# A change to a kernel

A Trainium2 kernel in Tile. Each change is traced through the code before it is run; then its result is given, and at the end why.

## The inputs

From the reference program:

~~~python
D_MODEL = 1024
BATCH = 1
SEQ = 256
DEPTH = 2
CHUNK = 64
Q_BLOCK = 128
N_A_LAYERS = DEPTH // 2
N_B_LAYERS = DEPTH - N_A_LAYERS
DIFF_HEADS = 8
DIFF_HEAD_DIM = D_MODEL // (2 * DIFF_HEADS)
DIFF_V_DIM = 2 * DIFF_HEAD_DIM
SB_HEADS = 16
SB_HEAD_DIM = D_MODEL // SB_HEADS
PEER_HEADS = 8
PEER_N_KEYS = 128
PEER_N_EXPERTS = PEER_N_KEYS * PEER_N_KEYS
PEER_TOPK = 16
PEER_QUERY_DIM = 128
PEER_HALF = PEER_QUERY_DIM // 2
PEER_TOKEN_BLOCK = 128
ROPE_THETA = 10000.0
LN_EPS = 1e-5
RMS_EPS = 1e-5
DEEPNORM_ALPHA = (2.0 * DEPTH) ** 0.25
DEEPNORM_BETA = (8.0 * DEPTH) ** -0.25
DEPTH_2 = 1
N_HEADS = 8
HEAD_DIM = D_MODEL // N_HEADS
ATTN_WIDTH = N_HEADS * HEAD_DIM
ROT_DIM = HEAD_DIM // 4
ROPE_THETA_2 = 500000.0
MOBA_BLOCK = 256
MOBA_TOPK = 3
Q_CHUNK = 32
LRU_WIDTH = D_MODEL
LRU_BLOCKS = 4
LRU_BLOCK_WIDTH = LRU_WIDTH // LRU_BLOCKS
CONV_WIDTH = 4
LRU_C = 8.0
D_FF = 4 * D_MODEL
NORM_EPS = 1e-6
MASK_VALUE = -1e30
_drawn_inputs = setup_inputs
def setup_inputs(seed=0):
    out = dict(first_inputs(seed))
    for name, value in second_inputs(seed + 1).items():
        if name != "x":
            out[name + "_2"] = value
    return out
def setup_inputs(seed=0):
    import zlib
    import numpy as np
    out = dict(_drawn_inputs(seed))
    spreads = {}
    factors = {'subln_g_a': 3.643, 'conv_b_2': 2.686, 'b_rg_a_2': 49.081, 'b_rg_i_2': 23.731}
    for name, (base, spread) in spreads.items():
        noise = np.random.default_rng([zlib.crc32(name.encode()), seed]).standard_normal(out[name].shape)
        drawn = base * np.exp(spread * noise) if base else spread * noise
        out[name] = jnp.asarray(drawn.astype(out[name].dtype))
    for name, factor in factors.items():
        out[name] = (out[name] * factor).astype(out[name].dtype)
    return out
~~~

## The kernel

This version passes the check below. Parts that the changes do not touch are left out, as marked.

~~~python
import math
from contextlib import ExitStack
import numpy as np
import concourse.bass as bass
import concourse.tile as tile
from concourse import mybir
F32 = mybir.dt.float32
F32R = mybir.dt.float32r
F16 = mybir.dt.float16
U16 = mybir.dt.uint16
I32 = mybir.dt.int32
AF = mybir.ActivationFunctionType
ALU = mybir.AluOpType
AX = mybir.AxisListType
P = 128
D = 1024
T = 256
NB = 2
KD = D // P
ALPHA = (2.0 * 2) ** 0.25
NEG = -1e30
LOWEST = -3.4028234663852886e38
GSCALE = 2.0 ** 14
PQ_EVERY = 6
PARTS = 3
DEFER = 6
ROUTE_US = 1.45
GSPLIT = 112
class Stream:
    def __init__(self, nc, raw, parts, srcs, ahead, split_ahead):
        self.nc, self.raw, self.parts, self.srcs = nc, raw, parts, srcs
        self.ahead, self.split_ahead = ahead, split_ahead
        self.loaded, self.cut, self.used = [], [], 0
        self.own = {}
    def load(self, upto):
        while len(self.loaded) < min(upto, len(self.srcs)):
            i = len(self.loaded)
            t = self.raw.tile([P, 1024], F32, tag="raw", name=f"raw{i}")
            self.nc.sync.dma_start(t, self.srcs[i])
            self.loaded.append(t)
    def split(self, upto, oldest):
        while len(self.cut) < min(upto, len(self.srcs)):
            i = len(self.cut)
            if i in self.own:
                pool, n = self.own[i], f"d{i}"
            else:
                if sum(j not in self.own for j in range(oldest, i + 1)) > PARTS:
                    return
                pool, n = self.parts, ""
            self.load(i + 1)
            raw = self.loaded[i]
            hi = pool.tile([P, 1024], F32R, tag="hi" + n, name=f"hi{i}")
            lo = pool.tile([P, 1024], F32R, tag="lo" + n, name=f"lo{i}")
            self.nc.scalar.copy(hi, raw)
            self.nc.vector.tensor_sub(lo, raw, hi)
            self.loaded[i] = None
            self.cut.append((hi, lo))
    def next(self, held=0):
        i = self.used
        self.used += 1
        self.load(i + 1 + self.ahead)
        self.split(i + 1 + self.split_ahead, i - held)
        got = self.cut[i]
        self.cut[i] = None
        return got
    def keep(self, first, count, pool):
        for i in range(self.used + first, self.used + first + count):
            assert i >= len(self.cut)
            self.own[i] = pool
class Background:
    def __init__(self):
        self.live, self.owed, self.taken = [], {}, 0
    def add(self, gen):
        self.live.append(gen)
    def two_banks(self):
        while self.taken == 2:
            yield
        self.taken += 1
    def tick(self, budget=0.0):
        self.taken = 0
        for g in list(self.live):
            spent = self.owed.pop(g, 0.0)
            while spent < budget or budget == 0.0:
                try:
                    cost = next(g)
                except StopIteration:
                    self.live.remove(g)
                    break
                if cost is None or budget == 0.0:
                    spent = budget
                    break
                spent += cost
            if g in self.live:
                self.owed[g] = spent - budget
    def drain(self):
        while self.live:
            self.tick()
class Kernel:
    def __init__(self, tc, ctx, a):
        self.tc, self.ctx, self.a = tc, ctx, a
        self.nc = tc.nc
        self.bg = Background()
        self.const = ctx.enter_context(tc.tile_pool(name="const", bufs=1))
        self.psp = ctx.enter_context(tc.tile_pool(name="psp", bufs=1, space=bass.MemoryType.PSUM))
        self.dram = ctx.enter_context(tc.tile_pool(name="dram", bufs=1, space=bass.MemoryType.DRAM))
        raw = ctx.enter_context(tc.tile_pool(name="raw", bufs=3))
        parts = ctx.enter_context(tc.tile_pool(name="parts", bufs=PARTS))
        self.st = Stream(self.nc, raw, parts, self.plan(), 2, 2)
        self.n = 0
        c = self.const
        self.xh = c.tile([P, KD, T], F32R, tag="xh", name="xh")
        self.xl = c.tile([P, KD, T], F32R, tag="xl", name="xl")
        self.ident = c.tile([P, P], F32, tag="ident", name="ident")
        self.nc.sync.dma_start(self.ident, a["c_ident"])
    def ps(self, tag):
        self.n += 1
        return self.psp.tile([P, 512], F32, tag=tag, name=f"ps_{tag}{self.n}", bufs={"acc": 4, "h": 2, "m": 2}[tag])
    def mm3(self, out, lh, ll, rh, rl, start, stop):
        mm = self.nc.tensor.matmul
        mm(out, lh, rh, start=start, stop=False)
        mm(out, lh, rl, start=False, stop=False)
        mm(out, ll, rh, start=False, stop=stop)
    def part(self, hi, lo, src):
        self.nc.scalar.copy(hi, src)
        self.nc.vector.tensor_sub(lo, src, hi)
    def proj_t(self, xh, xl):
        hi, lo = self.st.next()
        hi = hi.rearrange("p (k n) -> p k n", k=KD)
        lo = lo.rearrange("p (k n) -> p k n", k=KD)
        o = self.ps("h")[:, :T]
        for k in range(KD):
            self.mm3(o, hi[:, k], lo[:, k], xh[:, k], xl[:, k], k == 0, k == KD - 1)
        return o
    def mm_n(self, acc, xh, xl, hi, lo, start, stop):
        mm = self.nc.tensor.matmul
        for x, w, a, b in ((xh, hi, start, False), (xh, lo, False, False), (xl, hi, False, stop)):
            for half in range(2):
                mm(acc[half], x, w[:, half * 512 : half * 512 + 512], start=a, stop=b)
    def proj_n(self, xh, xl, count, pool, ready=None):
        defer = min(DEFER, count - 2)
        self.st.keep(count - defer, defer, pool)
        acc, held = None, []
# ... lines 143 to 146 left out
                acc = [[self.ps("acc") for _ in range(2)] for _ in range(NB)]
# ... lines 148 to 158 left out
        return acc
    def proj_half(self, xh, xl, dst):
        acc = [self.ps("h") for _ in range(NB)]
        mm = self.nc.tensor.matmul
        for j in range(4):
            hi, lo = self.st.next()
            for k in range(2):
                kk = 2 * j + k
                w = slice(k * 512, k * 512 + 512)
                for b in range(NB):
                    t = slice(b * P, b * P + P)
                    self.mm3(acc[b], xh[:, kk, t], xl[:, kk, t], hi[:, w], lo[:, w], kk == 0, kk == KD - 1)
            if j < 3:
                self.bg.tick()
        for b in range(NB):
            self.nc.scalar.copy(dst[:, b], acc[b])
        self.bg.tick()
    def rsqrt(self, pool, out, v, eps, scale=1.0):
        nc = self.nc
        x, y, z = (pool.tile([P, 1], F32, tag=f"rs_{c}", name=f"rs{c}{self.n}") for c in "xyz")
        self.n += 1
        nc.vector.tensor_scalar(x, v, scale, eps, ALU.mult, ALU.add)
        nc.vector.tensor_scalar(y.bitcast(I32), x.bitcast(I32), 1, None, ALU.logical_shift_right)
        nc.vector.tensor_scalar(y.bitcast(I32), y.bitcast(I32), -1.0, 1597463007.0, ALU.mult, ALU.add)
        for i in range(3):
            nc.vector.scalar_tensor_tensor(z, y, y, x, ALU.mult, ALU.mult)
            nc.vector.tensor_scalar(z, z, -0.5, 1.5, ALU.mult, ALU.add)
            nc.vector.tensor_tensor(out if i == 2 else y, y, z, ALU.mult)
    def bcast(self, pool, src, tag):
        t = pool.tile([P, D], F32, tag=tag, name=f"{tag}{self.n}")
        self.n += 1
        self.nc.sync.dma_start(t, src.unsqueeze(0).to_broadcast([P, D]))
        return t
    def gains(self, pool, tag, *srcs):
        t = pool.tile([P, len(srcs), D], F32, tag=tag, name=f"gains{self.n}")
        self.n += 1
        for i, src in enumerate(srcs):
            self.nc.sync.dma_start(t[:, i], src.unsqueeze(0).to_broadcast([P, D]))
        return [t[:, i] for i in range(len(srcs))]
    def transposed(self, b, src):
        for h in range(2):
            ps = self.ps("m")
            for j in range(4):
                k = h * 4 + j
                self.nc.tensor.transpose(ps[:, j * P : j * P + P], src[:, k * P : k * P + P], self.ident)
            v = ps.rearrange("p (k t) -> p k t", k=4)
            sl = (slice(None), slice(h * 4, h * 4 + 4), slice(b * P, b * P + P))
            self.part(self.xh[sl], self.xl[sl], v)
    def ln_stats(self, pool, b, acc, x):
        nc = self.nc
        y = pool.tile([P, D], F32, tag="ln_y", name=f"lny{self.n}", bufs=2)
        st = pool.tile([P, 2, 6], F32, tag="ln_s", name=f"lns{self.n}", bufs=2)
        mv = pool.tile([P, 2], F32, tag="ln_m", name=f"lnm{self.n}", bufs=2)
        r = pool.tile([P, 1], F32, tag="ln_r", name=f"lnr{self.n}", bufs=2)
# ... lines 213 to 220 left out
    def ln_apply(self, out, y, mean, r, g, beta):
        for h in range(2):
            s = slice(h * 512, h * 512 + 512)
            self.nc.vector.scalar_tensor_tensor(y[:, s], y[:, s], mean, g[:, s], ALU.subtract, ALU.mult)
            self.nc.vector.scalar_tensor_tensor(out[:, s], y[:, s], r, beta[:, s], ALU.mult, ALU.add)
    def layer_norm(self, pool, acc, x, g, beta, after=None):
        self.ln_apply(x[:, 0], *self.ln_stats(pool, 0, acc[0], x), g, beta)
        u0 = after(0) if after else x[:, 0]
        s1 = self.ln_stats(pool, 1, acc[1], x)
        self.transposed(0, u0)
        self.ln_apply(x[:, 1], *s1, g, beta)
        self.transposed(1, after(1) if after else x[:, 1])
# ... lines 233 to 246 left out
        for half in range(2):
# ... lines 248 to 252 left out
    def plan_peer(self, layer):
        a, out, n = self.a, [], 0
        for i in range(P):
            if i % PQ_EVERY == 0 and n < 8:
                out.append(a["peer_w_q"][layer * 8 + n])
                n += 1
            out.append(a["peer_u"][layer, i])
        return out + [a["peer_v"][layer, i] for i in range(P)]
    def layer0(self, pool_x):
        nc, tc, a = self.nc, self.tc, self.a
        with ExitStack() as ctx:
            one = ctx.enter_context(tc.tile_pool(name="l0", bufs=1))
            two = ctx.enter_context(tc.tile_pool(name="l0b", bufs=2))
            nc.scalar.preload_act_table_set("natural_log_exp_and_others")
            xt = one.tile([P, KD, T], F32, tag="xt", name="xt0")
            for i in range(4):
                nc.scalar.dma_start(xt[:, 2 * i : 2 * i + 2], a["xT"][:, 2 * i : 2 * i + 2])
                if i == 0:
                    self.st.load(1)
                self.part(self.xh[:, 2 * i : 2 * i + 2], self.xl[:, 2 * i : 2 * i + 2], xt[:, 2 * i : 2 * i + 2])
            self.st.split(2, 0)
            cos = one.tile([P, T], F32, tag="cos", name="cos0")
            sin = one.tile([P, T], F32, tag="sin", name="sin0")
            nc.sync.dma_start(cos, a["c_cos"])
            nc.sync.dma_start(sin, a["c_sin"])
            ones = one.tile([P, P], F32, tag="ones", name="ones0")
            nc.gpsimd.memset(ones, 1.0 / P)
            eps = one.tile([P, 1], F32, tag="eps", name="eps0")
            nc.gpsimd.memset(eps, 1e-5)
            lp = one.tile([P, 4, 64], F32, tag="lp", name="lp0")
            nc.sync.dma_start(lp.rearrange("p a b -> p (a b)"), a["lam"].unsqueeze(0).to_broadcast([P, 256]))
            gcol = one.tile([P, 1], F32, tag="gcol", name="gcol0")
            nc.sync.dma_start(gcol, a["subln"])
            nc.vector.tensor_scalar(gcol, gcol, 0.8, None, ALU.mult)
            lprod = one.tile([P, 2, 64], F32, tag="lprod", name="lprod0")
            ls = one.tile([P, 2], F32, tag="ls", name="ls0")
            lam = one.tile([P, 1], F32, tag="lamc", name="lam0")
            nc.vector.tensor_tensor(lprod, lp[:, 0:4:2], lp[:, 1:4:2], ALU.mult)
            nc.vector.tensor_reduce(ls, lprod, AX.X, ALU.add)
            nc.scalar.activation(ls, ls, AF.Exp)
            nc.vector.tensor_tensor(lam, ls[:, 0:1], ls[:, 1:2], ALU.subtract)
            nc.vector.tensor_scalar(lam, lam, 0.8 - 0.6 * math.exp(0.0), None, ALU.add)
            x = pool_x.tile([P, NB, D], F32, tag="x", name="x0")
            oh = one.tile([P, KD, T], F32R, tag="oh", name="oh0")
            ol = one.tile([P, KD, T], F32R, tag="ol", name="ol0")
            v = one.tile([P, NB, D], F32, tag="v", name="v0")
            halves, past, done = set(), set(), set()
            def rope(ab):
                mc = two.tile([P, 2, T], F32, tag="mc", name=f"mc{self.n}")
                ms = two.tile([P, 2, T], F32, tag="ms", name=f"ms{self.n}")
                r = two.tile([P, 2, T], F32, tag="rr", name=f"rr{self.n}", bufs=4)
                self.n += 1
                nc.gpsimd.tensor_tensor(mc, ab, cos.unsqueeze(1).to_broadcast([P, 2, T]), ALU.mult)
                nc.vector.tensor_tensor(ms, ab, sin.unsqueeze(1).to_broadcast([P, 2, T]), ALU.mult)
                yield
                nc.vector.tensor_tensor(r[:, 0], mc[:, 0], ms[:, 1], ALU.subtract)
                nc.vector.tensor_tensor(r[:, 1], mc[:, 1], ms[:, 0], ALU.add)
                yield r
            def scores(q, k):
                s = [self.ps("acc") for _ in range(4)]
                for qb in range(NB):
                    for ab in range(2):
                        for m in range(4):
                            rows = slice(32 * m, 32 * m + 32)
                            nc.tensor.matmul(
                                s[m][:, P * qb : P * qb + P * (qb + 1)],
                                q[rows, ab, qb * P : qb * P + P],
                                k[rows, ab, : P * (qb + 1)],
                                start=ab == 0,
                                stop=ab == 1,
                                tile_position=(32 * m, 0),
                            )
                return s
            def head(h, s):
                blocks = (slice(0, P), slice(P, 3 * P))
                p = two.tile([P, 2, 3 * P], F32, tag="p", name=f"p{h}", bufs=3)
                aa = two.tile([P, 3, P], F32, tag="aa", name=f"aa{h}", bufs=3)
                mx = two.tile([P, 2, 2], F32, tag="mx", name=f"mx{h}", bufs=4)
                sm = two.tile([P, 2, 2], F32, tag="sm", name=f"sm{h}", bufs=4)
                for m in range(2):
                    late = s[m][:64, 64:448].rearrange("p (a b) -> p a b", b=64)[:, 0:5:4]
                    nc.vector.memset(late, NEG)
                    for qb in range(NB):
                        nc.vector.tensor_reduce(mx[:, qb, m : m + 1], s[m][:, blocks[qb]], AX.X, ALU.max)
                nc.vector.tensor_scalar(mx, mx, -0.125, None, ALU.mult)
                for m in range(2):
                    for qb in range(NB):
# ... lines 340 to 362 left out
                ast = two.tile([P, 3 * P], F32, tag="ast", name=f"ast{h}", bufs=6)
                nc.scalar.copy(ast, at[:, : 3 * P])
                yield
                while h // 4 not in halves:
                    yield
                yield from self.bg.two_banks()
                o = self.ps("m")[:, :T]
                dv = slice(h * P, h * P + P)
                nc.tensor.matmul(o, v[:, 0, dv], ast[:, :T], start=True, stop=False)
                nc.tensor.matmul(o[:, P:T], v[:, 1, dv], ast[:, T:], start=False, stop=True)
                yield
                sq = two.tile([P, T], F32, tag="sq", name=f"sq{h}")
                of = two.tile([P, T], F32, tag="of", name=f"of{h}")
                nc.scalar.activation(sq, o, AF.Square)
                nc.scalar.copy(of, o)
                yield
                yield from self.bg.two_banks()
                ms = self.ps("m")[:, :T]
                nc.tensor.matmul(ms, ones, sq, start=True, stop=True)
                yield
                rs = two.tile([P, T], F32, tag="rs", name=f"rs{h}")
                nc.scalar.activation(rs, ms, AF.Ln, bias=eps)
                nc.scalar.activation(rs, rs, AF.Exp, scale=-0.5)
                nc.vector.scalar_tensor_tensor(of, of, gcol, rs, ALU.mult, ALU.mult)
                yield
                self.part(oh[:, h], ol[:, h], of)
                done.add(h)
            def group(g, qab, kab):
                parts = [rope(qab), rope(kab)]
                for r in parts:
                    next(r)
                yield
                q, k = (next(r) for r in parts)
                yield
                s = scores(q, k)
                self.bg.add(head(2 * g, s[:2]))
                self.bg.add(head(2 * g + 1, s[2:]))
            def qk_group(g):
                qab = two.tile([P, 2, T], F32, tag="qab", name=f"qab{g}")
                kab = two.tile([P, 2, T], F32, tag="kab", name=f"kab{g}")
                for i in range(4):
                    o = self.proj_t(self.xh, self.xl)
                    nc.scalar.copy((qab, kab)[i // 2][:, i % 2], o)
                    self.bg.tick()
                self.bg.add(group(g, qab, kab))
            self.proj_half(self.xh, self.xl, v[:, :, :512])
            halves.add(0)
            nc.sync.dma_start(x, a["x"].rearrange("(b p) d -> p b d", p=P))
            for g in range(4):
                qk_group(g)
            self.proj_half(self.xh, self.xl, v[:, :, 512:])
            halves.add(1)
            gb, bb = self.gains(one, "xt", a["ln_g"][0, 0], a["ln_b"][0, 0])
            acc = self.proj_n(oh, ol, KD, one, lambda k: k in done and len(past) == 8)
            self.layer_norm(two, acc, x, gb, bb)
            return x
    def layer1(self, spill):
        nc, tc, a = self.nc, self.tc, self.a
        mm = nc.tensor.matmul
        with ExitStack() as ctx:
            one = ctx.enter_context(tc.tile_pool(name="l1", bufs=1))
            two = ctx.enter_context(tc.tile_pool(name="l1b", bufs=2))
            nc.scalar.preload_act_table_set("natural_log_exp_and_others")
            W = 3 * P
            mask = one.tile([P, W], F32, tag="mask", name="mask1")
            nc.sync.dma_start(mask, a["c_mask1"])
            tri = one.tile([P, 2, P], F32, tag="tri", name="tri1")
            nc.sync.dma_start(tri, a["c_tri"])
            v = one.tile([P, NB, D], F32, tag="v", name="v1")
            oh = one.tile([P, KD, T], F32R, tag="oh", name="oh1")
            ol = one.tile([P, KD, T], F32R, tag="ol", name="ol1")
            x = one.tile([P, NB, D], F32, tag="x", name="x1")
            halves, past, done = set(), set(), set()
            def head(c, hh, z):
                n = f"1{c}{hh}"
                f32 = lambda t: two.tile([P, W], F32, tag=t, name=t + n)
                zm = two.tile([P, W], F32, tag="zm", name="zm" + n, bufs=4)
                nc.vector.tensor_tensor(zm, z[:, :W], mask, ALU.add)
                e = f32("e")
                nc.scalar.activation(e, zm, AF.Abs)
                nc.scalar.activation(e, e, AF.Exp, scale=-1.0)
                nc.scalar.activation(e, e, AF.Ln, bias=1.0)
                yield
                sp = f32("sp")
                nc.vector.scalar_tensor_tensor(sp, zm, 0.0, e, ALU.max, ALU.add)
                yield
                r = self.ps("acc")
                mm(r[:, :W], tri[:, 0], sp, start=True, stop=False)
                mm(r[:, P : 2 * P], tri[:, 1], sp[:, 2 * P :], start=False, stop=True)
                yield
                w = two.tile([P, W], F32, tag="w", name="w" + n, bufs=10)
                nc.vector.tensor_tensor(w, zm, r[:, :W], ALU.subtract)
                nc.scalar.activation(w, w, AF.Exp)
                past.add((c, hh))
                yield
                while c // 4 not in halves:
                    yield
                yield from self.bg.two_banks()
                o = self.ps("m")[:, :T]
                dv = slice(c * P, c * P + P)
                mm(o, v[:, 0, dv], w[:, :T], start=True, stop=False)
                mm(o[:, P:T], v[:, 1, dv], w[:, T:], start=False, stop=True)
                yield
                rows = slice(64 * hh, 64 * hh + 64)
                self.part(oh[rows, c], ol[rows, c], o[rows])
                done.add((c, hh))
            def chunk(c, k, q):
                zs = [self.ps("acc") for _ in range(2)]
                for hh in range(2):
                    r = slice(64 * hh, 64 * hh + 64)
                    mm(zs[hh][:, :T], k[r, :P], q[r], start=True, stop=True, tile_position=(64 * hh, 0))
                for hh in range(2):
                    r = slice(64 * hh, 64 * hh + 64)
                    mm(zs[hh][:, T:W], k[r, P:], q[r, P:], start=True, stop=True, tile_position=(64 * hh, 0))
                for hh in range(2):
                    self.bg.add(head(c, hh, zs[hh]))
# ... lines 479 to 481 left out
            for c in range(KD):
                k, q = (two.tile([P, T], F32, tag=t, name=f"{t}1{c}") for t in "kq")
# ... lines 484 to 495 left out
    def peer(self, layer, spill, begin):
        nc, tc, a = self.nc, self.tc, self.a
        mm = nc.tensor.matmul
        H = self.dram.tile([P, P, T], F32, tag="H", name=f"H{layer}", bufs=1)
        gctx = ExitStack()
        lctx = ExitStack()
        parts = ((gctx, GSPLIT, P), (lctx, 0, GSPLIT))
        G = []
        for c, first, end in parts:
            gp = c.enter_context(tc.tile_pool(name=f"g{layer}{first}", bufs=1, side="right"))
            G.append((gp.tile([P, end - first, T], F32, tag="G", name=f"G{layer}{first}"), first, end))
        with ExitStack() as ctx:
            one = ctx.enter_context(tc.tile_pool(name=f"u1{layer}", bufs=1))
            two = ctx.enter_context(tc.tile_pool(name=f"u2{layer}", bufs=2))
            iota4 = one.tile([P, P, 4], F16, tag="iota4", name=f"iota4{layer}")
            iotak = one.tile([P, 16, 8], F16, tag="iotak", name=f"iotak{layer}")
            nc.sync.dma_start(iota4, a["c_iota4"])
            nc.sync.dma_start(iotak, a["c_iotak"])
            IX = [one.tile([P, 2, 16, 8], U16, tag=f"ix{b}", name=f"ix{layer}{b}") for b in range(NB)]
            PO = [one.tile([P, 16, 8], U16, tag=f"po{b}", name=f"po{layer}{b}") for b in range(NB)]
            GS = [one.tile([P, 16, 8], F32, tag=f"gs{b}", name=f"gs{layer}{b}") for b in range(NB)]
            IDT = [one.tile([P, T], F16, tag=f"idt{c}", name=f"idt{layer}{c}") for c in range(2)]
            GH = one.tile([P, T], F16, tag="gh", name=f"gh{layer}")
            GL = one.tile([P, T], F16, tag="gl", name=f"gl{layer}")
            ready = {}
            def top16(vals, idx, src, w):
                nc.vector.max(vals[:, :8], src)
                nc.vector.max_index(idx[0], vals[:, :8], src)
                nc.vector.match_replace(w, vals[:, :8], src, LOWEST)
                nc.vector.max(vals[:, 8:], w)
                nc.vector.max_index(idx[1], vals[:, 8:], w)
            def routing():
                for h in range(8):
# ... lines 529 to 531 left out
                    sc = [self.ps("acc") for _ in range(2)]
# ... lines 533 to 538 left out
                    for b in range(NB):
                        vt = one.tile([P, 2, 16], F32, tag="vt", name=f"vt{layer}{h}{b}")
                        scr = one.tile([P, 512], F32, tag="scr", name=f"scr{layer}{h}{b}")
# ... lines 542 to 551 left out
                        gs = one.tile([P, 16], F32, tag="gs16", name=f"gs16{layer}{h}{b}")
# ... lines 553 to 560 left out
                for b in range(NB):
                    gm = one.tile([P, 1, 8], F32, tag="gm", name=f"gm{layer}{b}")
# ... lines 563 to 568 left out
                for b in range(NB):
                    sm = one.tile([P, 8], F32, tag="gsum", name=f"gsum{layer}{b}")
# ... lines 571 to 574 left out
                    for c in range(2):
                        pu = one.tile([P, 16, 8], U16, tag="pu", name=f"pu{layer}{b}{c}")
                        pf = one.tile([P, 16, 8], F16, tag="pf", name=f"pf{layer}{b}{c}")
                        xf = one.tile([P, 16, 8], F16, tag="xf", name=f"xf{layer}{b}{c}")
# ... lines 579 to 584 left out
                        idf = one.tile([P, 16, 8], F32, tag=f"idf{c}", name=f"idf{layer}{b}{c}")
                        yield 0.5
                        for k in (0, 8):
                            e = one.tile([P, 8, 16, 8], F16, tag="scr", name=f"e{layer}{b}{c}{k}")
# ... lines 589 to 612 left out
                    gsc = one.tile([P, P], F32, tag="gsc", name=f"gsc{layer}{b}")
# ... lines 614 to 618 left out
                for q in range(T // 4 + 2):
                    if q < T // 4:
                        t = slice(4 * q, 4 * q + 4)
                        oh1 = one.tile([P, P, 4], F16, tag="oh1", name=f"oh1{layer}{q}")
                        oh[q] = two.tile([P, 3, P, 4], F16, tag="oh3", name=f"oh3{layer}{q}", bufs=3)
# ... lines 624 to 630 left out
                        ps = self.ps("acc")
# ... lines 632 to 645 left out
            def store(i):
                if i in hs:
                    nc.sync.dma_start(H[:, 2 * i : 2 * i + 2], hs.pop(i))
            n = 0
            for i in range(P):
                if i % PQ_EVERY == 0 and n < 8:
                    o = self.proj_t(self.xh, self.xl)
                    qt = two.tile([P, T], F32, tag="qt", name=f"qt{layer}{n}")
                    sk = two.tile([P, P], F32, tag="sk", name=f"sk{layer}{n}")
# ... lines 655 to 660 left out
                if i % 2 == 0:
                    hs[i // 2] = two.tile([P, 2, T], F32, tag="hs", name=f"hs{layer}{i}")
# ... lines 663 to 668 left out
        with ExitStack() as ctx:
            two = ctx.enter_context(tc.tile_pool(name=f"v2{layer}", bufs=4, reuse_waits="tile"))
# ... lines 671 to 673 left out
            def weigh():
                i = len(wl)
                while len(hl) < min(i // 2 + 3, P // 2):
                    hl.append(two.tile([P, 2, T], F32, tag="hl", name=f"hl{layer}{len(hl)}"))
                    nc.sync.dma_start(hl[-1], H[:, 2 * len(hl) - 2 : 2 * len(hl)])
                w = two.tile([P, T], F32, tag="wf", name=f"wf{layer}{i}", bufs=2)
                pool, n = (two, "") if i < last else (lp, str(i))
                wh, wo = (pool.tile([P, T], F32R, tag=t + n, name=f"{t}{layer}{i}") for t in ("wh", "wo"))
                g, first, _ = G[0 if i >= GSPLIT else 1]
                nc.vector.tensor_tensor(w, g[:, i - first], hl[i // 2][:, i % 2], ALU.mult)
                wl.append((wh, wo))
                return wh, wo, w
            for i in range(2):
                self.part(*weigh())
            acc = [[self.ps("acc") for _ in range(2)] for _ in range(NB)]
            held = []
            for i in range(P):
                if i == GSPLIT:
                    lctx.close()
                    lp = lctx.enter_context(tc.tile_pool(name=f"ln{layer}", bufs=1, side="right", reuse_waits="tile"))
                    self.st.keep(last - i, DEFER, lp)
                    xr = lp.tile([P, NB, D], F32, tag="xr", name=f"xr{layer}")
# ... lines 696 to 716 left out
    def mean_square(self, pool, out, halves, eps, tag):
        nc = self.nc
        junk = pool.tile([P, 512], F32, tag="ms_j", name=f"msj{tag}", bufs=2)
        ss = pool.tile([P, 2], F32, tag="ms_s", name=f"mss{tag}", bufs=2)
        for h in range(2):
            nc.scalar.activation(junk, halves[h], AF.Square, accum_out=ss[:, h : h + 1])
        nc.vector.tensor_tensor(ss[:, 0:1], ss[:, 0:1], ss[:, 1:2], ALU.add)
        self.rsqrt(pool, out, ss[:, 0:1], eps, 1.0 / D)
    def pre_norm(self, pool, b, x, gain, tag):
        r = pool.tile([P, 1], F32, tag="pn_r", name=f"pnr{tag}{b}", bufs=2)
        u = pool.tile([P, D], F32, tag="pn_u", name=f"pnu{tag}{b}", bufs=2)
        self.mean_square(pool, r, (x[:, :512], x[:, 512:]), 1e-6, f"p{tag}{b}")
        for h in range(2):
            s = slice(h * 512, h * 512 + 512)
            self.nc.vector.scalar_tensor_tensor(u[:, s], x[:, s], r, gain[:, s], ALU.mult, ALU.mult)
        return u
    def post_norm(self, pool, b, acc, x, gain, tag):
        r = pool.tile([P, 1], F32, tag="qn_r", name=f"qnr{tag}{b}", bufs=2)
        u = pool.tile([P, D], F32, tag="qn_u", name=f"qnu{tag}{b}", bufs=2)
        self.mean_square(pool, r, acc, 1e-6, f"q{tag}{b}")
        for h in range(2):
            s = slice(h * 512, h * 512 + 512)
            self.nc.vector.scalar_tensor_tensor(u[:, s], acc[h], r, gain[:, s], ALU.mult, ALU.mult)
            self.nc.vector.tensor_tensor(x[:, s], x[:, s], u[:, s], ALU.add)
    def softplus_neg(self, pool, out, lam):
        nc = self.nc
        e, y, y2, acc = (pool.tile([P, KD], F32, tag=f"sp_{c}", name=f"sp_{c}") for c in ("e", "y", "y2", "a"))
# ... lines 744 to 756 left out
    def block2(self, spill):
# ... lines 758 to 760 left out
        keep = outer.enter_context(tc.tile_pool(name="b2o", bufs=1))
        with ExitStack() as ctx:
            one = ctx.enter_context(tc.tile_pool(name="b2", bufs=1))
            two = ctx.enter_context(tc.tile_pool(name="b2b", bufs=2))
            W = 3 * P
            mask = one.tile([P, W], F32, tag="mask", name="mask2")
            nc.sync.dma_start(mask, a["c_mask2"])
            cos = one.tile([P, NB, 16], F32, tag="cos", name="cos2")
            sin = one.tile([P, NB, 16], F32, tag="sin", name="sin2")
            nc.sync.dma_start(cos, a["c_cos2"])
            nc.sync.dma_start(sin, a["c_sin2"])
            cv = one.tile([P, KD, 8], F32, tag="cv", name="cv2")
            nc.sync.dma_start(cv, a["cols2"])
            nc.scalar.preload_act_table(AF.Exp)
            decay = one.tile([P, KD], F32, tag="decay", name="decay2")
            lam = one.tile([P, KD], F32, tag="lam", name="lam2")
# ... lines 777 to 779 left out
            qk = [one.tile([P, NB, D], F32, tag=t, name=t) for t in ("qn", "kn")]
            v = keep.tile([P, NB, D], F32, tag="vh", name="v2")
            ah = one.tile([P, KD, T], F32R, tag="ah", name="ah2")
            al = one.tile([P, KD, T], F32R, tag="al", name="al2")
            def rope(t, half):
                for b in range(NB):
                    z = t[:, b, half * 512 : half * 512 + 512].rearrange("p (h d) -> p h d", h=4)
                    x1, x2 = z[:, :, :16], z[:, :, 16:32]
                    c, s = (y[:, b : b + 1].to_broadcast([P, 4, 16]) for y in (cos, sin))
                    m = [one.tile([P, 4, 16], F32, tag=f"rm{j}", name=f"rm{j}{self.n}{b}") for j in range(4)]
                    for o, (i, j) in zip(m, ((x1, c), (x2, s), (x2, c), (x1, s))):
                        nc.vector.tensor_tensor(o, i, j, ALU.mult)
                    nc.vector.tensor_tensor(x1, m[0], m[1], ALU.subtract)
                    nc.vector.tensor_tensor(x2, m[2], m[3], ALU.add)
                self.n += 1
            blocks = (slice(0, P), slice(P, W))
            finished = set()
            def head(h):
                n = f"2{h}"
                d = slice(h * P, h * P + P)
                yield from self.bg.two_banks()
                pt = self.ps("m")
                for i in range(2):
                    for b in range(NB):
                        c = (2 * i + b) * P
                        nc.tensor.transpose(pt[:, c : c + P], qk[i][:, b, d], self.ident)
                yield
                th = two.tile([P, 2, T], F32, tag="th", name="th" + n)
                nc.scalar.copy(th.rearrange("p a b -> p (a b)"), pt)
                yield
                s = self.ps("acc")
                for qb in range(NB):
                    q, k = slice(qb * P, qb * P + P), slice(0, (qb + 1) * P)
                    mm(s[:, blocks[qb]], th[:, 0, q], th[:, 1, k], start=True, stop=True)
                yield
                sm = two.tile([P, W], F32, tag="sm", name="sm" + n)
                p = two.tile([P, W], F32, tag="p", name="p" + n)
                mx = two.tile([P, 2], F32, tag="mx", name="mx" + n)
                su = two.tile([P, 2], F32, tag="su", name="su" + n)
                nc.vector.tensor_tensor(sm, s[:, :W], mask, ALU.add)
                scale = P ** -0.5
                for qb in range(NB):
                    nc.vector.tensor_reduce(mx[:, qb : qb + 1], sm[:, blocks[qb]], AX.X, ALU.max)
                nc.vector.tensor_scalar(mx, mx, -scale, None, ALU.mult)
                for qb in range(NB):
                    nc.scalar.activation(
                        p[:, blocks[qb]], sm[:, blocks[qb]], AF.Exp, bias=mx[:, qb : qb + 1], scale=scale, accum_out=su[:, qb : qb + 1]
                    )
                yield
                nc.vector.reciprocal(su, su)
                for qb in range(NB):
                    nc.vector.tensor_scalar(p[:, blocks[qb]], p[:, blocks[qb]], su[:, qb : qb + 1], None, ALU.mult)
                yield
                yield from self.bg.two_banks()
                at = self.ps("m")
                for i in range(3):
                    c = slice(i * P, i * P + P)
                    nc.tensor.transpose(at[:, c], p[:, c], self.ident)
                yield
                pt = two.tile([P, W], F32, tag="pt", name="pt" + n, bufs=9)
                nc.scalar.copy(pt, at[:, :W])
                yield
                while not loaded:
                    yield
                yield from self.bg.two_banks()
                o = self.ps("m")[:, :T]
                mm(o, v[:, 0, d], pt[:, :T], start=True, stop=False)
                mm(o[:, P:T], v[:, 1, d], pt[:, T:], start=False, stop=True)
                yield
                self.part(ah[:, h], al[:, h], o)
                finished.add(h)
            def heads(first):
                for h in range(first, first + 4):
                    self.bg.add(head(h))
                    yield
                    yield
# ... lines 856 to 864 left out
            xc = one.tile([P, KD, T], F32, tag="xc", name="xc2")
            rr = one.tile([P, KD, T], F32, tag="rr", name="rr2")
            ii = one.tile([P, KD, T], F32, tag="ii", name="ii2")
            gg = one.tile([P, KD, T], F32, tag="gg", name="gg2")
            ga = one.tile([P, KD, T], F32, tag="ga", name="ga2")
            gl = one.tile([P, KD, T], F32, tag="gl", name="gl2")
            ya = one.tile([P, KD, T], F32, tag="ya", name="ya2")
            for half in range(2):
                ch = one.tile([P, 4, T], F32R, tag="ch", name=f"ch{half}")
                cl = one.tile([P, 4, T], F32R, tag="cl", name=f"cl{half}")
                for j in range(4):
                    c = half * 4 + j
                    o = self.proj_t(self.xh, self.xl)
                    xp = two.tile([P, T + 3], F32, tag="xp", name=f"xp{c}")
# ... lines 879 to 904 left out
            def lru():
# ... lines 906 to 913 left out
                aa = [two.tile([P, T], F32, tag="aa", name=f"aa{c}", bufs=KD) for c in range(KD)]
                for c in range(KD):
# ... lines 916 to 918 left out
                    m = two.tile([P, T], F32, tag="m2", name=f"m2{c}")
# ... lines 920 to 935 left out
            lh = one.tile([P, KD, T], F32R, tag="qn", name="lh2")
            ll = one.tile([P, KD, T], F32R, tag="kn", name="ll2")
# ... lines 938 to 949 left out
            mh = keep.tile([P, KD, T], F32R, tag="vh", name="mh2")
            ml = keep.tile([P, KD, T], F32R, tag="vl", name="ml2")
# ... lines 952 to 956 left out
        with tc.tile_pool(name="b2n", bufs=1, reuse_waits="tile") as two:
            x = two.tile([P, NB, D], F32, tag="x", name="x2")
# ... lines 959 to 968 left out
        with ExitStack() as ctx:
            one = ctx.enter_context(tc.tile_pool(name="mlp", bufs=1))
            two = ctx.enter_context(tc.tile_pool(name="mlpb", bufs=2))
            F = 32
            uh = one.tile([P, F, T], F32R, tag="uh", name="uh2")
            ul = one.tile([P, F, T], F32R, tag="ul", name="ul2")
            x = one.tile([P, NB, D], F32, tag="x", name="x3")
            nc.sync.dma_start(x, spill)
            gain = self.bcast(one, a["mlp_post_norm_2"][0], "gain")
            for c in range(F):
                r = two.tile([P, T], F32, tag="r", name=f"r{c}")
# ... lines 980 to 986 left out
def body(tc, a, stop="all"):
    nc = tc.nc
    with ExitStack() as ctx:
        ctx.enter_context(tc.manual_schedule())
        k = Kernel(tc, ctx, a)
        with tc.tile_pool(name="xa", bufs=1) as px:
# ... lines 993 to 996 left out
            spill = k.dram.tile([P, NB, D], F32, tag="xs", name="xs")
# ... lines 998 to 1006 left out
        def begin(pool):
            (pre,) = k.gains(pool, "pre", a["attn_pre_norm_2"][0])
            return lambda x: lambda b: k.pre_norm(pool, b, x[:, b], pre, "b")
# ... lines 1010 to 1014 left out
def layout(i):
    f = np.float32
    r = {}
    x = i["x"][0]
    r["x"] = x
    r["xT"] = np.ascontiguousarray(x.T.reshape(KD, P, T).transpose(1, 0, 2))
    def cols(w):
        return np.ascontiguousarray(w.reshape(KD, P, -1, P).transpose(2, 1, 0, 3)).reshape(-1, P, KD * P)
    def rows(w):
        return np.ascontiguousarray(w.reshape(-1, P, D))
    def halves(w):
        return np.ascontiguousarray(w.reshape(4, 2, P, 2, 512).transpose(3, 0, 2, 1, 4)).reshape(8, P, D)
    w = i["w_qkv_a"][0]
    order = []
    for g in range(4):
        for base in (0, D):
            for half in range(2):
                order += [base + (4 * g + m) * 64 + half * 32 + d for m in range(4) for d in range(32)]
    r["w_qk0"] = cols(w[:, np.array(order)])
    r["w_v0"] = halves(w[:, 2 * D :])
    r["w_o0"] = rows(i["w_o_a"][0])
    r["lam"] = i["lambda_qk_a"][0].reshape(-1)
    r["subln"] = i["subln_g_a"][0].reshape(P, 1)
    r["ln_g"], r["ln_b"] = i["ln_g"], i["ln_b"]
    pos = np.arange(T, dtype=f)
    inv = (f(10000.0) ** (-np.arange(0, 64, 2, dtype=f) / f(64))).astype(f)
    ang = (pos[:, None] * inv[None, :]).astype(f)
    r["c_cos"] = np.ascontiguousarray(np.tile(np.cos(ang).T, (4, 1))).astype(f)
    r["c_sin"] = np.ascontiguousarray(np.tile(np.sin(ang).T, (4, 1))).astype(f)
    r["c_ident"] = np.eye(P, dtype=f)
    r["c_iota4"] = np.tile(np.repeat(np.arange(P), 4).reshape(1, P, 4), (P, 1, 1)).astype(np.float16)
    r["c_iotak"] = np.tile(np.repeat(np.arange(16), 8).reshape(1, 16, 8), (P, 1, 1)).astype(np.float16)
    w = i["w_kv_b"]
    r["w_k1"] = cols(w[:, :D])
    r["w_v1"] = halves(w[:, D:])
    r["w_q1"] = cols(i["w_q_b"][0])
    r["w_o1"] = rows(i["w_o_b"][0])
    k, q = np.arange(P)[:, None], np.arange(P)[None, :]
    strict = np.where(k < q, 0.0, NEG).astype(f)
    r["c_mask1"] = np.concatenate([strict, np.zeros((P, P), f), strict], 1)
    r["c_tri"] = np.stack([(k >= q).astype(f), np.ones((P, P), f)], 1)
    w = i["w_in_2"][0]
    q2, k2, v2 = (halves(w[:, j * D : (j + 1) * D]) for j in range(3))
# ... lines 1058 to 1072 left out
    ang = (pos[:, None] * inv[None, :]).astype(f).reshape(NB, P, 16).transpose(1, 0, 2)
# ... lines 1074 to 1079 left out
def kernel(**inputs):
    import concourse.bacc as bacc
    from concourse.bass_utils import run_bass_kernel_spmd
    nc = bacc.Bacc("TRN2", target_bir_lowering=False, num_devices=1)
    arrays = {k: np.ascontiguousarray(v) for k, v in layout({k: np.asarray(v) for k, v in inputs.items()}).items()}
    a = {k: nc.dram_tensor(k, v.shape, mybir.dt.from_np(v.dtype), kind="ExternalInput").ap() for k, v in arrays.items()}
    a["out"] = nc.dram_tensor("out", (T, D), F32, kind="ExternalOutput").ap()
    with tile.TileContext(nc) as tc:
        body(tc, a)
    r = run_bass_kernel_spmd(nc, [arrays], core_ids=[0])
    return r.results[0]["out"].reshape(1, T, D)
~~~

## The check

Each version is built for the chip and then run in the instruction-level simulator with its race detector on. The run must end, and the outputs must be finite and agree with the reference within bounds. A version can fail by a data race, a semaphore race, a deadlock, NaN or inf, wrong values, a read of memory that it has not written, or a refusal by the build. The simulator fills memory that was never written with NaN and refuses most reads of bytes that still belong to an earlier tile. Tile gives a tile its slot at its first write; tiles of one tag take their slots in the order in which the code first writes them, while other ready work may be reordered; a deadlock over slots is found when the kernel is built.

## Change 1, to the kernel above

~~~diff
--- before.py
+++ after.py
@@ -267,10 +267,13 @@
             xt = one.tile([P, KD, T], F32, tag="xt", name="xt0")
             for i in range(4):
                 nc.scalar.dma_start(xt[:, 2 * i : 2 * i + 2], a["xT"][:, 2 * i : 2 * i + 2])
-                if i == 0:
-                    self.st.load(1)
-                self.part(self.xh[:, 2 * i : 2 * i + 2], self.xl[:, 2 * i : 2 * i + 2], xt[:, 2 * i : 2 * i + 2])
-            self.st.split(2, 0)
+                if i < 2:
+                    self.st.load(i + 1)
+            for i in range(4):
+                sl = (slice(None), slice(2 * i, 2 * i + 2))
+                self.part(self.xh[sl], self.xl[sl], xt[sl])
+                if i < 2:
+                    self.st.split(i + 1, 0)
             cos = one.tile([P, T], F32, tag="cos", name="cos0")
             sin = one.tile([P, T], F32, tag="sin", name="sin0")
             nc.sync.dma_start(cos, a["c_cos"])
@@ -297,31 +300,31 @@
             ol = one.tile([P, KD, T], F32R, tag="ol", name="ol0")
             v = one.tile([P, NB, D], F32, tag="v", name="v0")
             halves, past, done = set(), set(), set()
-            def rope(ab):
-                mc = two.tile([P, 2, T], F32, tag="mc", name=f"mc{self.n}")
-                ms = two.tile([P, 2, T], F32, tag="ms", name=f"ms{self.n}")
-                r = two.tile([P, 2, T], F32, tag="rr", name=f"rr{self.n}", bufs=4)
-                self.n += 1
-                nc.gpsimd.tensor_tensor(mc, ab, cos.unsqueeze(1).to_broadcast([P, 2, T]), ALU.mult)
-                nc.vector.tensor_tensor(ms, ab, sin.unsqueeze(1).to_broadcast([P, 2, T]), ALU.mult)
-                yield
-                nc.vector.tensor_tensor(r[:, 0], mc[:, 0], ms[:, 1], ALU.subtract)
-                nc.vector.tensor_tensor(r[:, 1], mc[:, 1], ms[:, 0], ALU.add)
+            def rope(o, n):
+                sw = two.tile([P, T], F32, tag="sw", name=f"sw{n}", bufs=4)
+                mc = two.tile([P, T], F32, tag="mc", name=f"mc{n}", bufs=4)
+                r = two.tile([P, T], F32, tag="rr", name=f"rr{n}", bufs=4)
+                for q in range(4):
+                    to, src = slice(32 * q, 32 * q + 32), slice(32 * (q ^ 1), 32 * (q ^ 1) + 32)
+                    nc.scalar.copy(sw[to], o[src])
+                nc.vector.tensor_tensor(mc, o, cos, ALU.mult)
+                nc.gpsimd.tensor_tensor(sw, sw, sin, ALU.mult)
+                yield
+                nc.vector.tensor_tensor(r, mc, sw, ALU.add)
                 yield r
             def scores(q, k):
-                s = [self.ps("acc") for _ in range(4)]
+                s = [self.ps("acc") for _ in range(2)]
                 for qb in range(NB):
-                    for ab in range(2):
-                        for m in range(4):
-                            rows = slice(32 * m, 32 * m + 32)
-                            nc.tensor.matmul(
-                                s[m][:, P * qb : P * qb + P * (qb + 1)],
-                                q[rows, ab, qb * P : qb * P + P],
-                                k[rows, ab, : P * (qb + 1)],
-                                start=ab == 0,
-                                stop=ab == 1,
-                                tile_position=(32 * m, 0),
-                            )
+                    for m in range(2):
+                        rows = slice(64 * m, 64 * m + 64)
+                        nc.tensor.matmul(
+                            s[m][:, P * qb : P * qb + P * (qb + 1)],
+                            q[rows, qb * P : qb * P + P],
+                            k[rows, : P * (qb + 1)],
+                            start=True,
+                            stop=True,
+                            tile_position=(64 * m, 0),
+                        )
                 return s
             def head(h, s):
                 blocks = (slice(0, P), slice(P, 3 * P))
@@ -371,8 +374,8 @@
                 nc.tensor.matmul(o, v[:, 0, dv], ast[:, :T], start=True, stop=False)
                 nc.tensor.matmul(o[:, P:T], v[:, 1, dv], ast[:, T:], start=False, stop=True)
                 yield
-                sq = two.tile([P, T], F32, tag="sq", name=f"sq{h}")
-                of = two.tile([P, T], F32, tag="of", name=f"of{h}")
+                sq = two.tile([P, T], F32, tag="sq", name=f"sq{h}", bufs=4)
+                of = two.tile([P, T], F32, tag="of", name=f"of{h}", bufs=4)
                 nc.scalar.activation(sq, o, AF.Square)
                 nc.scalar.copy(of, o)
                 yield
@@ -387,29 +390,22 @@
                 yield
                 self.part(oh[:, h], ol[:, h], of)
                 done.add(h)
-            def group(g, qab, kab):
-                parts = [rope(qab), rope(kab)]
-                for r in parts:
-                    next(r)
-                yield
+            def chunk(h, parts):
                 q, k = (next(r) for r in parts)
                 yield
-                s = scores(q, k)
-                self.bg.add(head(2 * g, s[:2]))
-                self.bg.add(head(2 * g + 1, s[2:]))
-            def qk_group(g):
-                qab = two.tile([P, 2, T], F32, tag="qab", name=f"qab{g}")
-                kab = two.tile([P, 2, T], F32, tag="kab", name=f"kab{g}")
-                for i in range(4):
-                    o = self.proj_t(self.xh, self.xl)
-                    nc.scalar.copy((qab, kab)[i // 2][:, i % 2], o)
+                self.bg.add(head(h, scores(q, k)))
+            def qk_head(h):
+                parts = []
+                for i in "qk":
+                    parts.append(rope(self.proj_t(self.xh, self.xl), f"{i}0{h}"))
+                    next(parts[-1])
                     self.bg.tick()
-                self.bg.add(group(g, qab, kab))
+                self.bg.add(chunk(h, parts))
             self.proj_half(self.xh, self.xl, v[:, :, :512])
             halves.add(0)
             nc.sync.dma_start(x, a["x"].rearrange("(b p) d -> p b d", p=P))
-            for g in range(4):
-                qk_group(g)
+            for h in range(KD):
+                qk_head(h)
             self.proj_half(self.xh, self.xl, v[:, :, 512:])
             halves.add(1)
             gb, bb = self.gains(one, "xt", a["ln_g"][0, 0], a["ln_b"][0, 0])
@@ -1025,12 +1021,7 @@
     def halves(w):
         return np.ascontiguousarray(w.reshape(4, 2, P, 2, 512).transpose(3, 0, 2, 1, 4)).reshape(8, P, D)
     w = i["w_qkv_a"][0]
-    order = []
-    for g in range(4):
-        for base in (0, D):
-            for half in range(2):
-                order += [base + (4 * g + m) * 64 + half * 32 + d for m in range(4) for d in range(32)]
-    r["w_qk0"] = cols(w[:, np.array(order)])
+    r["w_qk0"] = cols(w[:, : 2 * D].reshape(D, 2, KD, P).transpose(0, 2, 1, 3).reshape(D, 2 * D))
     r["w_v0"] = halves(w[:, 2 * D :])
     r["w_o0"] = rows(i["w_o_a"][0])
     r["lam"] = i["lambda_qk_a"][0].reshape(-1)
@@ -1040,7 +1031,7 @@
     inv = (f(10000.0) ** (-np.arange(0, 64, 2, dtype=f) / f(64))).astype(f)
     ang = (pos[:, None] * inv[None, :]).astype(f)
     r["c_cos"] = np.ascontiguousarray(np.tile(np.cos(ang).T, (4, 1))).astype(f)
-    r["c_sin"] = np.ascontiguousarray(np.tile(np.sin(ang).T, (4, 1))).astype(f)
+    r["c_sin"] = np.ascontiguousarray(np.concatenate([-np.sin(ang).T, np.sin(ang).T] * 2)).astype(f)
     r["c_ident"] = np.eye(P, dtype=f)
     r["c_iota4"] = np.tile(np.repeat(np.arange(P), 4).reshape(1, P, 4), (P, 1, 1)).astype(np.float16)
     r["c_iotak"] = np.tile(np.repeat(np.arange(16), 8).reshape(1, 16, 8), (P, 1, 1)).astype(np.float16)
~~~

### Trace

1. Hunks in order.
- Layer 0 opening: all four `xt` DMAs are issued first, with `load(1)` and `load(2)` between them. The `part` calls then alternate with `split(1,0)` and `split(2,0)`. Tags `xt`, `raw` (3 slots), `hi`/`lo` (3 slots).
- `rope(o, n)`: takes a PSUM tile of tag `h`. New tag `sw` (4 slots of `[P,T]`), with `mc` and `rr` now `[P,T]`; `ms` goes.
- `scores`: two `acc` banks instead of four, 64-row contraction, `tile_position=(64*m,0)`.
- `sq` and `of`: 4 slots instead of 2.
- `group`/`qk_group` become `chunk`/`qk_head`; tags `qab`, `kab` go; eight heads of two projections each.
- `layout`: column order of `w_qk0`, and the sign pattern of `c_sin`.

2. Does the stream still hold? `load(1)` and `load(2)` fill two of three `raw` slots. `split(1,0)` counts one un-owned entry and `split(2,0)` counts two, both at most `PARTS` = 3. `load(i + 1)` inside `split` adds nothing. Each `xh[sl]` is cut from `xt[sl]` after that slice's DMA, and Tile supplies that wait. The four slices cover k = 0..7 before the first `proj_half`. `gains(one, "xt", ...)` still takes the slot at 2·1024·4 = 8192 bytes, which is the size of `xt`.

3. Are the weights fed in the order in which the code uses them? `w[:, : 2*D].reshape(D, 2, KD, P).transpose(0,2,1,3)` puts column block 2h at q columns 128h..128h+127 and block 2h+1 at k columns D+128h onward. `cols` then gives 16 blocks, as before (4 groups × 4). `plan` is partly left out, but the number of blocks and their place between the two `proj_half` calls are unchanged: 4 blocks, 16 calls of `proj_t`, 4 blocks. `qk_head` takes "q" then "k", which fits. Old subhead `4*g + m` covered columns 64·(4g+m), so head h = 2g owned subheads 2h and 2h+1. These are rows 0–63 and 64–127 of the new block.

4. Is the rotation the same? Old: r0 = x0·cos − x1·sin, r1 = x1·cos + x0·sin. New rows 0–31 hold x0. For q = 0, `sw[0:32]` comes from `o[32:64]` = x1, times `c_sin` rows 0–31 = −sin. For q = 1, `sw[32:64]` = x0 times +sin. q = 2 and 3 repeat this for the second subhead. `ang.T` has 32 rows, so the concatenation has 128. `cos` tiles the same 32 rows four times. `mc + sw` gives both halves correctly. The printed readers of `c_sin` are in layer 0 only; block 2 loads `c_sin2`.

5. Are the new operands legal? ScalarE reads PSUM and writes SBUF with fp32 on 32 partitions, starting at 0/32/64/96, input and output in different quadrants. The Trainium skill takes each operand's partitions from its own start and dim 0, which leaves input and output starts separate. It does not state a rule that refuses this shift. VectorE `mc` has one PSUM input and one SBUF input. GpSimd touches only `sw` and `sin`, both SBUF. The final add has two SBUF inputs, both starting at partition 0. The four copies write all of `sw` before GpSimd reads it.

6. ACT reads bank `o` four times, and DVE then reads the same bank for `mc` with no data dependency between them. Is that a collision? The Trainium skill's PSUM page makes read against read on one bank and quadrant an error. Tile's bank tracker, however, orders any same-bank pair of different engines within one tensor, and `o` is one tensor. The reads are therefore ordered.

7. Does `h` reuse get stuck? `qk_head` calls `next(parts[-1])` directly after `proj_t`, so the readers of each `o` come before the next projection but one. `proj_half` afterwards takes both `h` slots after those readers. No cycle.

8. `scores`: for qb = 0, columns 0–127; for qb = 1, 128–383. `start=True` at qb = 1 clears bits of the bank and not its data, and nothing accumulates afterwards on the qb = 0 columns. m = 0 and m = 1 use different row tiles and different banks, so the row-tile collision cannot arise. `late` covers columns 64–127 and 320–383, inside the written 0–383.

9. Do `sw`, `mc`, `rr` slots cycle? Trace order: q0, tick, k0, tick, add chunk 0; q1 writes `sw` number 3; tick runs chunk 0's adds and frees two; k1 writes number 4; tick runs `scores(0)`. At most three of four `sw` are pending. `rr` q and k are written in one tick and read in the next, before the next pair is written.

10. Do `acc` slots cycle? `scores(0)` falls in tick 2 of head 1, `scores(1)` in tick 2 of head 2, and `scores(2)` in tick 2 of head 3, reusing slots of head 0. Head 0 has by then run four steps: two in head 2's ticks and two in head 3's. It precedes chunk 2 in `live`, because it was appended earlier. The old code gave heads 0 and 1 ticks 3, 4, 1, 2, also four steps, before group 1's scores. The reads of `s` sit in the partly left-out `head`, but they get the same count of steps. For the last head, chunk 7 issues scores at `proj_half` j = 1, after head 5's fourth step.

11. Can the two `m` banks deadlock now that heads are two ticks apart? With `at` at step a, `o` falls at a+2 and `ms` at a+4, so heads 0, 1, 2 ask together and `two_banks` delays head 2 by a tick. Later, head 2's `ms` is traced before head 3's `sq`/`of`, which free the slot it needs. That wait is PE on ACT. The ACT reads depend only on head 3's `o` matmul, issued a tick earlier on PE, and nothing before them on ACT depends on head 2's new `ms`. The wait resolves. The old pairs met the same shape: `ms` of heads 2, 3 against `ast` copies of heads 4, 5.

12. `sq`/`of` slots: heads 4 and 5 wait for `halves.add(1)`, and heads 4–7 can pass two per tick. `of` lives from its copy to `part` three steps later. Four slots hold all four heads at once, and heads 0–3 are ahead of them. `rs` is written and consumed within one step. `ast` holds at most heads 4–7 in six slots. `p` and `aa` number h+3 now come six ticks after h, against four before.

13. Does `proj_n` still reach `ready`? It is partly left out. After the final `proj_half` tick every head is at least as far as before: head 7 has done two steps, against one. Space shrinks: 24 KiB of `qab`, `kab`, `mc`, `ms`, `rr` become 12 KiB, with 4 KiB added for `sq`/`of`. New names `swq00` to `swk07` are unique.

14. Weighing: no fault follows from any step. The riskiest new access is `nc.scalar.copy(sw[to], o[src])` beside the DVE read of `o`. It is closed by Tile's ordering within the tensor and by the tile being fully written by the four copies. Remaining doubt is the `m` bank order of step 11, the partition shift of step 5, and small rounding changes reaching the top-k choices. The forecast is a pass.

Verdict before the run: it passes the check (chance of passing: 83 in 100).

### Result

The version passed the check.

## Why change 1 passed

A near version deadlocked:

~~~text
DeadlockException: Deadlock detected!
Tile swq01_323 (needed by I-326, InstTensorCopy from kernel.py::309) is waiting for a slot of tag 'sw' of pool 'l0b' (bufs=2); all of that tag's slots are held by swk00_283, swq00_243.
Tile raw12_489 (needed by I-490, InstDMACopy from kernel.py::39) is waiting for a slot of tag 'raw' of pool 'raw' (bufs=3); all of that tag's slots are held by raw10_380, raw11_437, raw9_334.
If the tiles on a line above must be live at the same time, raise bufs= for their tag or give some of them another tag.
  line 1078, in kernel: with tile.TileContext(nc) as tc:
~~~

From that version to this one:

~~~diff
--- before.py
+++ after.py
@@ -302,6 +302,6 @@
             halves, past, done = set(), set(), set()
             def rope(o, n):
-                sw = two.tile([P, T], F32, tag="sw", name=f"sw{n}")
-                mc = two.tile([P, T], F32, tag="mc", name=f"mc{n}")
+                sw = two.tile([P, T], F32, tag="sw", name=f"sw{n}", bufs=4)
+                mc = two.tile([P, T], F32, tag="mc", name=f"mc{n}", bufs=4)
                 r = two.tile([P, T], F32, tag="rr", name=f"rr{n}", bufs=4)
                 for q in range(4):
@@ -375,6 +375,6 @@
                 nc.tensor.matmul(o[:, P:T], v[:, 1, dv], ast[:, T:], start=False, stop=True)
                 yield
-                sq = two.tile([P, T], F32, tag="sq", name=f"sq{h}")
-                of = two.tile([P, T], F32, tag="of", name=f"of{h}")
+                sq = two.tile([P, T], F32, tag="sq", name=f"sq{h}", bufs=4)
+                of = two.tile([P, T], F32, tag="of", name=f"of{h}", bufs=4)
                 nc.scalar.activation(sq, o, AF.Square)
                 nc.scalar.copy(of, o)
~~~

The place most exposed is the `sw` and `mc` slots in `rope`. `qk_head` runs each rope's first half at once through `next(parts[-1])`. The add that last reads `sw` and `mc` is written only when `chunk` is ticked.

`self.bg.add(chunk(h, parts))` follows both ticks of its own head. The code therefore writes `swq00`, `swk00`, then `swq01`, and only the tick after that emits chunk 0's two adds. Three `sw` tiles must be live together, and likewise three `mc`. `bufs=4` covers that; the tick then frees two before `swk01` is written.

The near version took the pool's `bufs=2`. Its message names this pattern: `swq01_323` waits while `swk00_283, swq00_243` hold every slot of tag `sw`. Their release needs adds written after the waiting copy. The rule, that a tag's slots must cover the tiles live in code order when the reads that free a slot cannot run before the waiting write, comes from the code and the message. The `raw12_489` line is likely a follow-on, since the weight stream stalls behind stuck work.

The same edit widens `sq` and `of`. The message does not name them. Heads 4 to 7 now come two ticks apart and heads 4 and 5 wait on `halves.add(1)`, so two slots would likely have blocked too; that is not run. A deadlock found in building gives no program, and this pass shows nothing about the chip.

The trace in hindsight. Step 9 decided it: it counted three pending `sw` tiles against four slots, and the near version's message, where two slots were full at the third tile, agrees.

Step 10 is false in "ticks 3, 4, 1, 2". The old `group` issued scores in tick 3, and `tick` walks a copy of `live`, so heads 0 and 1 stepped in ticks 4, 1, 2, 3. The count of four steps stands. Step 12's "against four before" is true for even h only: the old code added heads in pairs every four ticks, so for odd h number h+3 came eight ticks after h, and the new six is a shorter gap there.

Step 11's offsets, step 10's reads of `s` and step 13's `ready` rest on left-out lines of `head` and `proj_n`. Under the simulator the pass settles the `m` bank order, the partition-shifted copies, the ACT and DVE reads of one `o`, and the rounding doubt. No second fault was named.

To carry over. When a generator's first half is run at once and its second half is left to a later tick, count how many tiles of each tag are first written before the last reader of the oldest is emitted, and compare that with `bufs`.
